# A change to a kernel

A Trainium2 kernel in raw Bass. Each change is traced through the code before it is run; then its result is given, and at the end why.

## The inputs

From the reference program:

~~~python
D_MODEL = 1024
BATCH = 1
SEQ = 256
DEPTH = 4
CHUNK = 64
N_MIXERS = 3
HEAD_DIM = 64
N_HEADS = D_MODEL // HEAD_DIM
D_FF = -(-8 * D_MODEL // (3 * 256)) * 256
RMS_EPS = 1e-6
ROPE_THETA = 10000.0
RW_DECAY_LORA = max(32, int(round(1.8 * D_MODEL ** 0.5 / 32)) * 32)
RW_AAA_LORA = max(32, int(round(1.8 * D_MODEL ** 0.5 / 32)) * 32)
RW_MV_LORA = max(32, int(round(1.3 * D_MODEL ** 0.5 / 32)) * 32)
RW_GATE_LORA = max(32, int(round(0.6 * D_MODEL ** 0.8 / 32)) * 32)
RW_GN_EPS = HEAD_DIM * 1e-5
SB_QBLOCK = 128
DS_TOPK_MAX = 256
DS_IDX_HEADS = 8
DS_IDX_DIM = 64
DS_QBLOCK = CHUNK
DS_IN_WIDTH = 3 * D_MODEL + DS_IDX_HEADS * DS_IDX_DIM + DS_IDX_DIM + DS_IDX_HEADS
N_RWKV = (DEPTH + 2) // 3
N_SB = (DEPTH + 1) // 3
N_DSA = DEPTH // 3
DEPTH_2 = 2
GRID_W = 64
CTX_LEN = 256
EPS = 1e-6
N_MOD = 9
D_FF_2 = 2816
CONV_A_W = 256
CONV_A_K = 3
SGU_W = 256
SGU_GROUPS = 4
SGU_GROUP_W = SGU_W // SGU_GROUPS
CHUNK_2 = 128
DA_HEADS = 4
DA_HEAD_DIM = 64
CONF_W = 256
def setup_inputs(seed=0):
    out = dict(first_inputs(seed))
    for name, value in second_inputs(seed + 1).items():
        if name != "x":
            out[name + "_2"] = value
    return out
def setup_inputs(seed=0):
    import zlib
    import numpy as np
    out = dict(_drawn_inputs(seed))
    spreads = {}
    factors = {'norm_mix': 3.098,
     'norm_ffn': 3.861,
     'rw_w1': 8.0,
     'rw_w2': 8.0,
     'rw_a0': 3.478,
     'rw_v0': 8.0,
     'rw_v1': 3.573,
     'rw_v2': 3.525,
     'rw_k_k': 5.325,
     'rw_k_a': 3.224,
     'rw_ln_w': 7.197,
     'rw_ln_b': 7.513,
     'ds_q_norm': 8.0,
     'ds_k_norm': 8.0,
     'norm_g_2': 4.588,
     'sgu_b_2': 56.1,
     'lam_p_2': 3.077,
     'subln_g_2': 200.0,
     'conf_db_2': 64.0,
     'conf_ln_g_2': 200.0,
     'conf_ln_b_2': 200.0,
     'final_g_2': 23.686}
    for name, (base, spread) in spreads.items():
        noise = np.random.default_rng([zlib.crc32(name.encode()), seed]).standard_normal(out[name].shape)
        drawn = base * np.exp(spread * noise) if base else spread * noise
        out[name] = jnp.asarray(drawn.astype(out[name].dtype))
    for name, factor in factors.items():
        out[name] = (out[name] * factor).astype(out[name].dtype)
    return out
~~~

## The kernel

This version passes the check below. Parts that the changes do not touch are left out, as marked.

~~~python
from contextlib import ExitStack, contextmanager
import numpy as np
import concourse.bass as bass
import concourse.mybir as mybir
F32 = mybir.dt.float32
F32R = mybir.dt.float32r
ACT = mybir.ActivationFunctionType
ALU = mybir.AluOpType
AX_X = mybir.AxisListType.X
P = 128
S = 256
TT = S // P
D = 1024
C = D // P
H = 16
DH = 64
# ... lines 17 to 25 left out
GN_EPS = DH * 1e-5
# ... lines 27 to 30 left out
RING = 4
KPAN = 8
D2 = 2
N_MOD = 9
# ... lines 35 to 57 left out
    def after(self, eng, sem, n=1):
        have = self.at(eng, sem) + n
        self.start(eng, sem, have)
        if (sem, name_of(eng)) in self.turns:
            i, per = self.turns[sem, name_of(eng)]
            assert have > 0
            return i * per + have
        return have if have > 0 else None
# ... lines 66 to 72 left out
        for sem, k in per.items():
# ... lines 74 to 77 left out
    def __init__(self, name, steps, panels, tokens_out=False, direct=False, by_chunk=False):
        self.name, self.steps, self.panels = name, steps, panels
# ... lines 80 to 93 left out
    return Projection(name, C, [(w, 0, 0, 1, 0, operand)], by_chunk=True)
# ... lines 95 to 133 left out
    for lv in range(6):
# ... lines 135 to 139 left out
    at, cols, n = {}, [], 0
    for name, a in parts.items():
        a = np.asarray(a, np.float32)
        at[name] = (n, a.shape[1])
# ... lines 144 to 147 left out
    rows, at, n = [], {}, 0
# ... lines 149 to 151 left out
        at[name] = n
# ... lines 153 to 156 left out
    rows, at, n = [], {}, 0
    for name, k in (("conv_a_w_2", CA_K * D2), ("conf_dw_2", CF_K * D2), ("conf_db_2", D2),
                    ("conf_ln_g_2", D2), ("conf_ln_b_2", D2)):
        at[name] = n
# ... lines 161 to 163 left out
def build(nc, a, out, CONST_AT):
# ... lines 165 to 171 left out
    with ExitStack() as ctx:
        place = [-(-nc.sbuf_base // 64) * 64]
        def sb(name, cols, dt=F32, at=None):
            off = place[0] if at is None else at
            t = nc.alloc_sbuf_tensor_at(name, [P, cols], dt, offset=off)
            if at is None:
                place[0] += -(-cols * 4 // 64) * 64
            return t
        def sem(name):
            return ctx.enter_context(nc.semaphore(name))
        def v3(t, n=S):
            return t[:, :].rearrange("p (c t) -> p c t", t=n)
        SLOT = KPAN * P
        AW = S + 64
        raw = [sb(f"raw{i}", SLOT) for i in range(RING)]
        whi = [sb(f"whi{i}", SLOT, F32R) for i in range(RING)]
        wlo = [sb(f"wlo{i}", SLOT, F32R) for i in range(RING)]
        ada_raw = [sb(f"ada_raw{i}", SLOT, at=place[0] - (2 * RING - i) * SLOT * 4) for i in range(2 * RING)]
        X = sb("X", C * S)
        CTX = sb("CTX", C * S)
        place[0] += 192
        a_at = place[0]
        AH, AL = sb("AH", C * AW, F32R), sb("AL", C * S, F32R)
        VEC = sb("VEC", C * AW, at=a_at)
        place[0] += 64
        cst = sb("cst", sum(n for _, n in CONST_AT.values()))
# ... lines 198 to 204 stand in the diff
        hid = sb("hid", S)
        place[0] += (64 - place[0]) % 256
        w_at = []
        W = []
# ... lines 209 to 213 left out
        OUTH = sb("OUTH", C * S, F32R, at=w_at[7])
        OUTL = sb("OUTL", C * S, F32R, at=w_at[8])
# ... lines 216 to 224 left out
        bank = [ctx.enter_context(nc.psum_tensor(f"bank{i}", [P, 512], F32)) for i in range(8)]
        def const(name):
            o, n = CONST_AT[name]
            return cst[:, o:o + n]
        VEC_v, VEC2_v = v3(VEC, AW)[:, :, AW - NV:AW], v3(VEC2, NV2)
        def vec(name, row, c):
            return VEC_v[:, c, VAT[name] + row:VAT[name] + row + 1]
# ... lines 232 to 234 left out
        after, repeat = counts.after, counts.repeat
        const_landed = sem("const_landed")
        rows_landed = sem("rows_landed")
        x_rows_landed = sem("x_rows_landed")
        rows2_landed = sem("rows2_landed")
        const_rest_landed = sem("const_rest_landed")
# ... lines 241 to 246 stand in the diff
        ada_landed = [sem(f"ada_landed{i}") for i in range((ADA_SETS - 1) * RING)]
        hi_ready = sem("hi_ready")
        lo_ready = sem("lo_ready")
        panels_done = sem("panels_done")
        bank_free = sem("bank_free")
        operand_ready = sem("operand_ready")
# ... lines 253 to 266 left out
        dve_step = sem("dve_step")
        act_step = sem("act_step")
        out_landed = sem("out_landed")
        head_in = sem("head_in")
        head_sums = sem("head_sums")
        head_taken = sem("head_taken")
        root_ready = sem("root_ready")
# ... lines 274 to 277 left out
        lora_taken = sem("lora_taken")
# ... lines 279 to 317 left out
        hi_part = sem("hi_part")
# ... lines 319 to 349 left out
        OUT = (v3(OUTH), v3(OUTL))
        HID = (v3(HH), v3(HL))
        BR = (v3(BRH), v3(BRL))
        G = {}
# ... lines 354 to 364 left out
        for layer in range(DEPTH):
# ... lines 366 to 429 left out
        def load_panel(sp, g, s, slot, k=0):
# ... lines 431 to 462 left out
        def sp_panels(sp, name):
# ... lines 464 to 466 left out
            def step(s, j):
                for k in range(g.pps):
                    slot = (g.p0 + j * g.pps + k) % RING
# ... lines 470 to 478 left out
        def pool_panels(pool, name):
            g = G[name]
            def step(s, j):
                for k, (_, _, _, nk, _, _) in enumerate(g.panels):
                    slot = (g.p0 + j * g.pps + k) % RING
# ... lines 484 to 488 left out
        def act_round(act, g, q):
            slot, n = (g.p0 + q) % RING, g.panels[q % g.pps][3] * g.width
            act.wait_ge(raw_landed[slot], after(act, raw_landed[slot], 16))
            act.activation(whi[slot][:, 0:n], raw[slot][:, 0:n], ACT.Copy).then_inc(hi_ready, 1)
# ... lines 493 to 533 left out
        def act_high_parts(act, name, until):
            f = FFN[name]
            for c in range(high_made[0], until):
# ... lines 537 to 549 left out
                if c == C - 1:
                    act.activation(SQLAST[:, :], xc, ACT.Square).then_inc(last_square, 1)
            high_made[0] = max(high_made[0], until)
        def dve_low_parts(dve, name, until):
            only_squares = FFN[name].gain is None
            for c in range(low_made[0], min(until, C - 1) if only_squares else until):
                dve.wait_ge(hi_part, after(dve, hi_part))
                if not only_squares:
                    dve.tensor_tensor(AL_v[:, c, :], SCALED, AH_v[:, c, 0:S], ALU.subtract).then_inc(operand_ready, 1)
                if c == 0:
                    dve.tensor_copy(SQSUM[:, :], SQUARE).then_inc(scaled_taken, 1)
                elif c < C - 1:
                    done = scaled_taken if c < C - 2 else partial_squares
                    dve.wait_ge(scaled_taken, after(dve, scaled_taken))
                    dve.tensor_tensor(SQSUM[:, :], SQUARE, SQSUM[:, :], ALU.add).then_inc(done, 1)
# ... lines 565 to 589 left out
        def act_squares(act, x, until):
            for c in range(squared[0], until):
                o = slice(c * S, (c + 1) * S)
                act.activation(W[8][:, o], x[:, o], ACT.Square).then_inc(squares_ready, 1)
            squared[0] = max(squared[0], until)
        def pe_panels(pe, name, fills=1, by_hand=False, chunked=False, chunk_ready=operand_ready, after_first=None):
            g = G[name]
            known = [0]
            if not chunked:
                pe.wait_ge(operand_ready, after(pe, operand_ready, fills))
# ... lines 600 to 603 left out
            def tokens_step(s, j):
                for k, (_, _, k0, nk, _, (oh, ol)) in enumerate(g.panels):
                    slot = (g.p0 + j * g.pps + k) % RING
                    pe.wait_ge(lo_ready, after(pe, lo_ready))
                    for tt in range(TT):
                        if k == 0:
                            free_bank()
                        ps = bank[(g.t0 + j * g.tiles + tt) % RING][:, 0:g.width]
                        for c in range(nk):
                            wh, wl = (t[slot][:, c * g.width:(c + 1) * g.width] for t in (whi, wlo))
# ... lines 614 to 617 left out
                    mm.then_inc(panels_done, 1)
            def step(s, j):
# ... lines 620 to 622 left out
                for k, (_, _, k0, nk, tile, (oh, ol)) in enumerate(g.panels):
                    slot = (g.p0 + j * g.pps + k) % RING
                    ps = bank[(g.t0 + j * g.tiles + tile) % RING]
                    if tile not in started:
                        free_bank()
                    pe.wait_ge(lo_ready, after(pe, lo_ready))
                    last_panel = tile not in [x[4] for x in g.panels[k + 1:]]
                    for c in range(nk):
                        if chunked and isinstance(s, int) and s == 0 and k0 + c == known[0]:
                            pe.wait_ge(chunk_ready, after(pe, chunk_ready))
                            known[0] += 1
                        wh, wl = (t[slot][:, c * P:(c + 1) * P] for t in (whi, wlo))
                        for n, (w, o) in enumerate(((wh, oh), (wh, ol), (wl, oh))):
                            mm = pe.matmul(ps[:, 0:o.shape[2]], w, o[:, k0 + c, :], start=tile not in started and c == n == 0,
                                           stop=last_panel and c == nk - 1 and n == 2)
                    started.add(tile)
                    mm.then_inc(panels_done, 1)
                    if after_first and isinstance(s, int) and s == k == 0:
                        after_first()
            if by_hand:
# ... lines 643 to 648 stand in the diff
                dve.wait_ge(panels_done, after(dve, panels_done, g.pps))
                take(s, j, [bank[(g.t0 + j * g.tiles + t) % RING] for t in range(g.tiles)])
            if by_hand:
                return lambda s: step(s, s % g.body)
            steps_of(dve, g, {panels_done: g.body * g.pps, **{k: v * g.body for k, v in (per or {}).items()}}, step)
            dve.wait_ge(bank_free, tiles_of(name))
        def take_copy(dve, dst, scale=None):
            def take(s, j, banks):
                o = dst[:, bass.ds(s * S, S)]
                if scale is None:
                    dve.tensor_copy(o, banks[0][:, 0:S]).then_inc(bank_free, 1)
                else:
                    dve.tensor_scalar(o, banks[0][:, 0:S], scale, None, ALU.mult).then_inc(bank_free, 1)
# ... lines 662 to 667 left out
        def take_residual(dve, x, gate=None):
            def take(s, j, banks):
                o = x[:, bass.ds(s * S, S)]
                if gate is None:
                    dve.tensor_tensor(o, o, banks[0][:, 0:S], ALU.add).then_inc(bank_free, 1)
                else:
                    dve.scalar_tensor_tensor(o, banks[0][:, 0:S], gate[:, bass.ds(s, 1)], o,
                                                          ALU.mult, ALU.add).then_inc(bank_free, 1)
            return take
        def split(dve, src, dst=None):
            hi, lo = dst or A
            n = src.shape[1] // S
            src = src[:, :].rearrange("p (c t) -> p c t", t=S)
            dve.tensor_copy(hi[:, 0:n], src).then_inc(dve_step, 1)
            dve.wait_ge(dve_step, after(dve, dve_step))
            dve.tensor_tensor(lo[:, 0:n], src, hi[:, 0:n], ALU.subtract).then_inc(operand_ready, 1)
            dve.wait_ge(operand_ready, after(dve, operand_ready))
        def act_norm(act, x, h=None, shift=None):
# ... lines 686 to 688 left out
            act.activation(STD[:, :], bank[4][:, 0:S], ACT.Sqrt, bias=eps[:, 0:1], scale=1.0 / D).then_inc(std_ready, 1)
            if h is None:
                return
            for c in range(C):
                o, i = AH_v[:, c, 0:S], h[:, c * S:(c + 1) * S]
                act.wait_ge(h_ready, after(act, h_ready))
                if shift:
                    act.activation(o, i, ACT.Identity, bias=shift(c)).then_inc(hi_part, 1)
                else:
                    act.activation(o, i, ACT.Copy).then_inc(hi_part, 1)
# ... lines 699 to 703 left out
        def dve_norm(dve, x, gain, h, shift=None, to_operand=True):
# ... lines 705 to 707 left out
            def rest(c):
                o = slice(c * S, (c + 1) * S)
                dve.wait_ge(h_ready, after(dve, h_ready))
                dve.wait_ge(hi_part, after(dve, hi_part))
# ... lines 712 to 715 left out
                op.then_inc(operand_ready, 1)
# ... lines 717 to 723 left out
            if to_operand:
                rest(C - 2)
                rest(C - 1)
                dve.wait_ge(operand_ready, after(dve, operand_ready, C))
# ... lines 728 to 738 left out
        def act_ffn(act, name):
# ... lines 740 to 742 left out
            def gate(s, j, k):
                if k == 0 and isinstance(s, int) and s == 0:
                    act.wait_ge(sums_ready, after(act, sums_ready))
                    act.activation(STD[:, :], bank[4][:, 0:S], ACT.Sqrt, bias=eps[:, 0:1], scale=1.0 / D).then_inc(std_ready, 1)
# ... lines 747 to 763 left out
        def pe_ffn_down(pe, name, by_hand=False):
            return pe_panels(pe, f"{name}.down", chunked=True, chunk_ready=hidden_ready, by_hand=by_hand)
        def dve_ffn(dve, name):
# ... lines 767 to 769 left out
            dve.wait_ge(operand_ready, after(dve, operand_ready, C))
# ... lines 771 to 775 left out
            def step(s, j):
                banks = [bank[(g.t0 + j * g.tiles + t) % RING] for t in range(g.tiles)]
                b = j % 2
                dve.wait_ge(panels_done, after(dve, panels_done))
# ... lines 780 to 782 left out
                dve.wait_ge(panels_done, after(dve, panels_done))
# ... lines 784 to 797 left out
                dve.tensor_tensor(HL[:, o], hidden, HH[:, o], ALU.subtract).then_inc(hidden_ready, 1)
# ... lines 799 to 802 left out
        def pe_heads(pe, mat, src, chunks=C, first=4):
            pe.wait_ge(head_in, after(pe, head_in))
            for c in range(chunks):
                mm = pe.matmul(bank[first + c // 2][:, (c % 2) * S:(c % 2 + 1) * S], mat, src[:, c * S:(c + 1) * S],
                               start=True, stop=True)
                if c % 2 or c == chunks - 1:
                    mm.then_inc(head_sums, 1)
        def dve_heads(dve, take, chunks=C, first=4):
            for c in range(0, chunks, 2):
                dve.wait_ge(head_sums, after(dve, head_sums))
                n = min(2, chunks - c) * S
                op = take(slice(c * S, c * S + n), bank[first + c // 2][:, 0:n])
            return op
        def act_inverse_root(act, t):
            act.activation(t, t, ACT.Ln).then_inc(act_step, 1)
            act.wait_ge(act_step, after(act, act_step))
            act.activation(t, t, ACT.Exp, scale=-0.5).then_inc(root_ready, 1)
        offset = sb("offset", 4)
        RW_H, RW_D, RW_XA, RW_XB, RW_R, RW_K, RW_A, RW_CUM, RW_G = W[0], W[1], W[2], CTX, W[3], W[4], W[6], W[7], W[8]
        RW_Q, RW_P, RW_B, RW_C, RW_Y, RW_BONUS = W[3], W[0], W[1], W[4], W[6], W[2]
# ... lines 823 to 829 left out
        KK_MIN = 1e-24
        HALF = [slice(h * Q4 // 2, (h + 1) * Q4 // 2) for h in range(2)]
        INV_BANKS = [(bank[0], bank[1], bank[2]), (bank[3], bank[4], bank[6])]
        OUT_BANKS, STATE_BANKS = (bank[5], bank[4]), (bank[2], bank[6])
# ... lines 834 to 839 stand in the diff
        def rw_values(layer):
            return VF if layer == 0 else W[5]
        def lora_parts(layer):
            parts = [("w", RW_XB, lw1, L_W), ("a", RW_XB, la1, L_A)]
# ... lines 844 to 858 left out
        def pe_lora(pe, part, first=False):
            name, x, w1, n = part
            pe.wait_ge(lora_in, after(pe, lora_in))
            if not first:
                pe.wait_ge(lora_taken, after(pe, lora_taken, 4))
# ... lines 864 to 875 left out
            for t in range(C):
                if t >= 4:
                    pe.wait_ge(lora_taken, after(pe, lora_taken))
# ... lines 879 to 889 left out
        def act_lora(act, part, j):
# ... lines 891 to 903 left out
            for t in range(C):
# ... lines 905 to 911 left out
                op.then_inc(lora_taken, 1)
# ... lines 913 to 918 left out
        def act_entry(act, layer):
            if layer:
# ... lines 921 to 923 left out
                act.activation(STD[:, :], bank[4][:, 0:S], ACT.Sqrt, bias=eps[:, 0:1], scale=1.0 / D).then_inc(std_ready, 1)
            tile = act_panels(act, f"rw{layer}.r", by_hand=True)
            def high(c):
                act.wait_ge(mixed_ready, after(act, mixed_ready))
                act.activation(AH_v[:, c, 0:S], rw_mixed(c), ACT.Copy).then_inc(hi_part, 1)
# ... lines 929 to 940 left out
        def pe_entry(pe, layer):
# ... lines 942 to 944 left out
            oh, ol = g.panels[0][5]
            assert g.t0 % RING == 0
            pe.wait_ge(x_ready if layer == 0 else bank_free, 4 if layer == 0 else g.t0)
            counts.start(pe, bank_free, g.t0 + g.n_tiles - RING)
            for k in range(C):
                slot = (g.p0 + k) % RING
                pe.wait_ge(lo_ready, after(pe, lo_ready))
                pe.wait_ge(operand_ready, after(pe, operand_ready))
                for t in range(C):
                    ps = bank[t // 2][:, (t % 2) * S:(t % 2 + 1) * S]
                    wh, wl = (w[slot][:, t * P:(t + 1) * P] for w in (whi, wlo))
# ... lines 956 to 958 left out
                mm.then_inc(panels_done, 1)
        def dve_entry(dve, layer):
# ... lines 961 to 970 left out
            for i in range(C + 2):
# ... lines 972 to 976 left out
                if 1 <= i <= C:
# ... lines 978 to 980 left out
                    dve.tensor_tensor(RW_D[:, o + 1:o + S], rw_h(c)[:, 0:S - 1], RW_H[:, o + 1:o + S],
                                      ALU.subtract).then_inc(dve_step, 1)
                    dve.wait_ge(dve_step, after(dve, dve_step))
                    if c >= 2:
                        dve.wait_ge(operand_ready, after(dve, operand_ready))
                    dve.scalar_tensor_tensor(rw_mixed(c), RW_D[:, o:o + S], vec("rw_mix", 2 * layer, c), rw_h(c),
                                             ALU.mult, ALU.add).then_inc(mixed_ready, 1)
                if i >= 2:
                    c = i - 2
                    dve.wait_ge(hi_part, after(dve, hi_part))
                    dve.tensor_tensor(AL_v[:, c, :], rw_mixed(c), AH_v[:, c, 0:S], ALU.subtract).then_inc(operand_ready, 1)
            dve.wait_ge(mixed_ready, after(dve, mixed_ready, 2))
            dve.wait_ge(operand_ready, after(dve, operand_ready, 2))
        def dve_take_r(dve, layer):
            dve.wait_ge(panels_done, after(dve, panels_done, C))
            for b in range(RING):
                dve.tensor_copy(RW_R[:, b * 2 * S:(b + 1) * 2 * S], bank[b][:, :]).then_inc(bank_free, 2)
            dve.wait_ge(bank_free, tiles_of(f"rw{layer}.r"))
        def act_rwkv(act, layer):
# ... lines 1000 to 1005 left out
            act_panels(act, f"rw{layer}.k")
            act_lora(act, parts[1], j)
            act_panels(act, f"rw{layer}.v")
            for part in parts[2:]:
                act_lora(act, part, j)
            act.wait_ge(head_taken, after(act, head_taken))
            act_inverse_root(act, RW_BONUS[:, :])
            act.wait_ge(decay_ready, after(act, decay_ready))
            act.activation(RW_CUM[:, :], RW_XB[:, :], ACT.Exp, scale=-DECAY).then_inc(exp_ready, 1)
            act.activation(RW_XB[:, :], RW_XB[:, :], ACT.Exp, scale=DECAY).then_inc(exp_ready, 1)
            act_ada_rows(act, bank[0], ADA_FIRST)
            act_ada_place(act, layer // 3, bank[0], 0, ADA_FIRST)
            for ch in range(NCH):
                for k, t in enumerate((VT, BT, CT)):
                    act.wait_ge(turned_ready, after(act, turned_ready))
                    act.activation(t, bank[5 + k % 2][:, :], ACT.Copy).then_inc(turned_taken, 1)
                act.wait_ge(rhs_ready, after(act, rhs_ready))
                act.activation(RHS, bank[3][:, :], ACT.Copy).then_inc(rhs_taken, 1)
                for lv in range(1, 6):
# ... lines 1025 to 1041 stand in the diff
                group, quarter = ada_panel_of(rnd, j)
                row = group if group < ADA_FIRST else (group - ADA_FIRST) % RING
                data, landed = ada_slot(rnd, j)
                if half == 0:
                    pe.wait_ge(landed, after(pe, landed, 16))
                c = quarter * (ADA_ROWS // P) + half
                mm = pe.matmul(ps[32 * row:32 * row + 32, :], cond[:, 32 * c:32 * c + 32], data[:, half * ADA_N:(half + 1) * ADA_N],
# ... lines 1049 to 1051 left out
        def pe_ada_turn(pe, ps, groups):
            n = 32 * groups
            pe.wait_ge(ada_rows, after(pe, ada_rows))
            for k in range(ADA_N // P):
                mm = pe.transpose(ps[:, k * P:k * P + n], ada_tok[0:n, k * P:(k + 1) * P], const("ident")[0:n, 0:n])
            mm.then_inc(ada_turned, 1)
        def act_ada_rows(act, ps, groups):
            act.wait_ge(direct_used, after(act, direct_used, RING * groups))
            act.activation(ada_tok[0:32 * groups, :], ps[0:32 * groups, :], ACT.Copy).then_inc(ada_rows, 1)
        def act_ada_place(act, l, ps, first, groups):
# ... lines 1062 to 1067 left out
        def pe_ada_start(pe, layer):
            for slot in range(RING):
                counts.start(pe, raw_landed[slot], 16 * G[f"ada{layer // 3}"].p0 // RING)
            pe.wait_ge(bank_free, tiles_of(f"rw{layer}.v"))
# ... lines 1072 to 1075 left out
        def pe_scan(pe, layer):
# ... lines 1077 to 1081 left out
            def fill():
                ch, v = visits[0] // VISITS, visits[0] % VISITS
# ... lines 1084 to 1093 left out
            for ch in range(NCH):
# ... lines 1095 to 1141 left out
                for h in range(2):
# ... lines 1143 to 1150 left out
                    if ch < NCH - 1:
# ... lines 1152 to 1158 left out
        def pe_rwkv(pe, layer):
# ... lines 1160 to 1165 left out
            pe_panels(pe, f"rw{layer}.k")
            pe_lora(pe, parts[1])
            pe_panels(pe, f"rw{layer}.v")
            for part in parts[2:]:
                pe_lora(pe, part)
            pe.wait_ge(lora_taken, after(pe, lora_taken, 4))
            if layer == 0:
                pe.wait_ge(const_rest_landed, after(pe, const_rest_landed, 16))
            pe_heads(pe, const("headones"), RW_D)
# ... lines 1175 to 1183 stand in the diff
                                         const(mask).unsqueeze(1).to_broadcast([P, dst.shape[1] // DH, DH]), ALU.mult)
            def eye_minus(t):
                v = t.rearrange("p (c t) -> p c t", t=DH)
                return dve.scalar_tensor_tensor(v, v, -1.0, const("eye64").unsqueeze(1).to_broadcast([P, C, DH]),
                                                ALU.mult, ALU.add)
            wend = WEND[:, :].rearrange("p (c n) -> p c n", n=NCH)
            for ch in range(NCH):
                for k, (dst, mask) in enumerate(((N_, "before"), (L_, "below"), (GCP, "before"), (GBQ, "upto"), (GCQ, "upto"))):
# ... lines 1192 to 1203 left out
                for lv in range(1, 6):
                    for h, banks in zip(HALF, INV_BANKS):
                        dve.wait_ge(inv_off, after(dve, inv_off))
                        last = dve.tensor_tensor(IY[:, h], IY[:, h], banks[1][:, h], ALU.subtract)
                        if lv < 5:
                            dve.tensor_tensor(IX[:, h], IX[:, h], banks[2][:, h], ALU.subtract)
# ... lines 1210 to 1221 stand in the diff
                        dve.tensor_tensor(STATE[:, h], STATE[:, h], src, ALU.add).then_inc(dve_step, 1)
                        dve.wait_ge(dve_step, after(dve, dve_step))
                        src = STATE[:, h]
# ... lines 1225 to 1232 stand in the diff
            dve_entry(dve, layer)
            def mixed(k, dst):
                for c in range(C):
                    cs = slice(c * S, (c + 1) * S)
                    op = dve.scalar_tensor_tensor(dst[:, cs], RW_D[:, cs], vec("rw_mix", 6 * j + k, c), RW_H[:, cs],
                                                  ALU.mult, ALU.add)
# ... lines 1239 to 1246 left out
            split(dve, RW_XA)
# ... lines 1248 to 1263 left out
            dve.wait_ge(lora_taken, after(dve, lora_taken, 16))
            if layer:
                dve.wait_ge(lora_mid, after(dve, lora_mid))
                dve.wait_ge(lora_taken, after(dve, lora_taken, 8))
                dve.tensor_tensor(RW_D[:, :], VF[:, :], V[:, :], ALU.subtract).then_inc(dve_step, 1)
                dve.wait_ge(dve_step, after(dve, dve_step))
                dve.tensor_tensor(RW_D[:, :], RW_D[:, :], RW_XA[:, :], ALU.mult).then_inc(dve_step, 1)
# ... lines 1271 to 1275 left out
            dve.tensor_tensor(b[:, :], kk[:, :], kk[:, :], ALU.mult).then_inc(head_in, 1)
            dve.wait_ge(head_in, after(dve, head_in))
            t = RW_BONUS
            dve.scalar_tensor_tensor(v3(t), v3(RW_A), -1.0, vec_b("rw_k_a", j), ALU.add, ALU.mult).then_inc(dve_step, 1)
            dve.wait_ge(dve_step, after(dve, dve_step))
            dve.scalar_tensor_tensor(RW_K[:, :], t[:, :], 1.0, RW_K[:, :], ALU.add, ALU.mult).then_inc(dve_step, 1)
            dve.wait_ge(dve_step, after(dve, dve_step))
            dve_heads(dve, lambda s, ps: dve.tensor_scalar(t[:, s], ps, KK_MIN, None, ALU.max)).then_inc(head_taken, 1)
            dve.wait_ge(head_taken, after(dve, head_taken))
# ... lines 1285 to 1287 left out
            for c in range(C):
                cs = slice(c * S, (c + 1) * S)
                op = dve.tensor_tensor_scan(RW_XB[:, cs], const("carry"), RW_CUM[:, cs], 0.0, ALU.mult, ALU.add)
# ... lines 1291 to 1294 left out
            dve.tensor_tensor(v3(b), v3(b), vec_b("rw_r_k", j), ALU.mult).then_inc(head_in, 1)
            dve.wait_ge(head_in, after(dve, head_in))
            dve.wait_ge(root_ready, after(dve, root_ready))
            dve.tensor_tensor(kk[:, :], kk[:, :], t[:, :], ALU.mult).then_inc(dve_step, 1)
            dve.wait_ge(dve_step, after(dve, dve_step))
            dve_heads(dve, lambda s, ps: dve.tensor_tensor(t[:, s], ps, V[:, s], ALU.mult))
# ... lines 1301 to 1305 left out
            dve.tensor_copy(WEND[:, :].unsqueeze(2), g64[1][:, :, CHUNK - 1:CHUNK])
            dve.tensor_tensor(RW_Q[:, :], RW_R[:, :], RW_CUM[:, :], ALU.mult)
            dve.wait_ge(exp_ready, after(dve, exp_ready))
            dve.tensor_tensor(RW_C[:, :], RW_K[:, :], RW_XB[:, :], ALU.mult)
# ... lines 1310 to 1338 stand in the diff
        def slots(t, n=4):
            return [t[:, k * HS:(k + 1) * HS] for k in range(n)]
        SB_AT = [sum(S - j * P for j in range(st)) for st in range(TT + 1)]
        SB_N = SB_AT[TT]
# ... lines 1343 to 1347 left out
        SB_BANK = (4, 5, 2, 3)
        def head_rows(hd):
            return slice(DH * (hd % 2), DH * (hd % 2) + DH), hd // 2
        def pe_sb(pe):
            pe_norm(pe)
            for n in "qkv":
                pe_panels(pe, f"sb.{n}", fills=0, chunked=n == "q")
# ... lines 1355 to 1385 left out
            pairs = [(hd, hd + 1) for hd in range(0, H, 2)]
# ... lines 1387 to 1404 left out
        def act_sb(act):
# ... lines 1406 to 1408 left out
            pairs = [(hd, hd + 1) for hd in range(0, H, 2)]
            def softplus(pair_):
                for hd in pair_:
                    act.wait_ge(z_ready, after(act, z_ready))
                    act.activation(SB_SP[hd % 4], bank[SB_BANK[hd % 4]][:, 0:SB_N], ACT.Abs).then_inc(act_step, 1)
                for hd in pair_:
                    act.wait_ge(act_step, after(act, act_step))
                    act.activation(SB_SP[hd % 4], SB_SP[hd % 4], ACT.Exp, scale=-1.0).then_inc(act_step, 1)
                for hd in pair_:
                    act.wait_ge(act_step, after(act, act_step))
                    act.activation(SB_SP[hd % 4], SB_SP[hd % 4], ACT.Ln, bias=1.0).then_inc(exps_ready, 1)
            softplus(pairs[0])
            for g, pair_ in enumerate(pairs):
                if g + 1 < len(pairs):
                    softplus(pairs[g + 1])
                for hd in pair_:
                    act.wait_ge(logit_ready, after(act, logit_ready))
                    act.activation(SB_LOG[hd % 8], SB_LOG[hd % 8], ACT.Exp).then_inc(att_raw, 1)
# ... lines 1427 to 1429 left out
        def dve_sb(dve, layer):
# ... lines 1431 to 1434 left out
            def masked(hd):
                b = hd % 4
                dve.wait_ge(exps_ready, after(dve, exps_ready))
                ps = bank[SB_BANK[b]][:, 0:SB_N]
                dve.scalar_tensor_tensor(SB_SP[b], ps, 0.0, SB_SP[b], ALU.max, ALU.add).then_inc(dve_step, 1)
                dve.wait_ge(dve_step, after(dve, dve_step))
                dve.tensor_tensor(SB_MASKED[b], SB_SP[b], const("earlier"), ALU.mult).then_inc(later_in, 1)
# ... lines 1442 to 1451 left out
                dve.tensor_tensor(o, o, const("earlier"), ALU.mult).then_inc(att_ready, 1)
# ... lines 1453 to 1456 left out
            pairs = [(hd, hd + 1) for hd in range(0, H, 2)]
# ... lines 1458 to 1769 left out
        def sp_setup(sp):
            sp.dma_start(cst[:, 0:IDENT], a["const"][:, 0:IDENT]).then_inc(const_landed, 16)
# ... lines 1772 to 1784 left out
        def sp_const_rest(sp):
            sp.dma_start(cst[:, IDENT:], a["const"][:, IDENT:]).then_inc(const_rest_landed, 16)
# ... lines 1787 to 1794 left out
        def pe_setup(pe):
# ... lines 1796 to 1799 left out
            for c in range(C):
                mm = pe.transpose(bank[6][:, c * NV:(c + 1) * NV], ROWS[0:NV, c * P:(c + 1) * P], const("ident")[0:NV, 0:NV])
# ... lines 1802 to 1806 left out
        def pe_small_tables(pe):
            pe.wait_ge(rows2_landed, after(pe, rows2_landed, 16 * N_TABLES))
            for c in range(2):
                pe.transpose(bank[5][:, c * NV2:(c + 1) * NV2], ROWS2[0:NV2, c * P:(c + 1) * P], const("ident")[0:NV2, 0:NV2])
            pe.transpose(bank[5][:, 2 * NV2:2 * NV2 + 12], ROWS3[0:12, :], const("ident")[0:12, 0:12]).then_inc(vec_turned, 1)
            pe.wait_ge(vec_ready, after(pe, vec_ready, 2))
        def dve_turn_in(dve, dst, quarters=((0, 0), (1, 1), (2, 2), (3, 3))):
            for k, b in quarters:
                dve.wait_ge(x_turned, after(dve, x_turned))
                dve.tensor_copy(dst[:, k * 2 * S:(k + 1) * 2 * S], bank[b][:, :]).then_inc(x_ready, 1)
                dve.wait_ge(x_ready, after(dve, x_ready))
# ... lines 1818 to 1823 stand in the diff
            dve_turn_in(dve, X, ((0, 0), (1, 1)))
            dve.wait_ge(const_landed, after(dve, const_landed, 16))
            dve.wait_ge(std_ready, after(dve, std_ready))
            dve.reciprocal(X_INV, X_SUMS).then_inc(dve_step, 1)
            dve.wait_ge(dve_step, after(dve, dve_step))
            for tt in range(TT):
                op = dve.tensor_scalar(STD[:, tt * P:(tt + 1) * P], const("ident"), X_INV[:, tt:tt + 1], None, ALU.mult)
# ... lines 1831 to 1840 left out
        def act_setup(act):
            act.wait_ge(x_rows_landed, after(act, x_rows_landed, 16))
            for tt in range(TT):
                op = act.activation(W[3][:, tt * D:(tt + 1) * D], XROWS[:, tt * D:(tt + 1) * D], ACT.Square,
                                    accum_out=X_SUMS[:, tt:tt + 1])
            op.then_inc(act_step, 1)
            act.wait_ge(act_step, after(act, act_step))
            act.wait_ge(consts_set, after(act, consts_set))
            act.activation(X_SUMS, X_SUMS, ACT.Sqrt, bias=eps[:, 0:1], scale=1.0 / D).then_inc(std_ready, 1)
# ... lines 1850 to 1879 left out
        def act_lambda(act):
            act.wait_ge(lam_sums, after(act, lam_sums))
            act.activation(LAM[:, 0:2], bank[6][:, 0:2], ACT.Exp).then_inc(lam_exp, 1)
        def pe_lambda(pe):
            pe.wait_ge(lam_in, after(pe, lam_in))
            pe.matmul(bank[6][:, 0:2], const("headones"), LAM[:, 2:4], start=True, stop=True).then_inc(lam_sums, 1)
# ... lines 1886 to 1889 left out
        def dve_lambda_out(dve, l):
            dve.wait_ge(lam_exp, after(dve, lam_exp))
            dve.tensor_tensor(LAM[:, 4:5], LAM[:, 1:2], LAM[:, 0:1], ALU.subtract).then_inc(dve_step, 1)
            dve.wait_ge(dve_step, after(dve, dve_step))
            dve.tensor_scalar(LAM[:, 5:6], LAM[:, 4:5], -lam_init[l], None, ALU.add).then_inc(dve_step, 1)
            dve.wait_ge(dve_step, after(dve, dve_step))
        def dve_modulation(dve, l):
# ... lines 1897 to 1899 left out
            bias = VEC_v[:, :, row:row + N_MOD].rearrange("p c n -> p n c")
            for k, s in enumerate("xc"):
                m = MOD[l, s]
                dve.tensor_tensor(m.rearrange("p (n c) -> p n c", c=C), b4[:, :, :, k], bias, ALU.add).then_inc(dve_step, 1)
                dve.wait_ge(dve_step, after(dve, dve_step))
                for n in range(3):
                    g = VAT["norm_g_2"] + 3 * l + n
                    dve.scalar_tensor_tensor(
                        GAIN[l, s][:, n * C:(n + 1) * C], m[:, (3 * n + 1) * C:(3 * n + 2) * C], 1.0,
                        VEC_v[:, :, g], ALU.add, ALU.mult).then_inc(dve_step, 1)
# ... lines 1910 to 1922 left out
        for layer in range(DEPTH):
# ... lines 1924 to 1971 left out
        DP = [[W[6][:, (2 * b + m) * HS:(2 * b + m + 1) * HS] for m in range(2)] for b in range(2)]
# ... lines 1973 to 2052 left out
        def act_diff(act, s):
            nk = S * len(keys_of(s))
            def powers(u):
                b = u % 2
                act.wait_ge(da_max, after(act, da_max))
                for m in range(2):
                    op = act.activation(DP[b][m][:, 0:nk], bank[4 + m][:, 0:nk], ACT.Exp, scale=DA_D ** -0.5,
                                        bias=da_top[:, 4 * b + m:4 * b + m + 1],
# ... lines 2061 to 2068 left out
        def dve_diff(dve, s):
# ... lines 2070 to 2080 left out
            def mix(u):
# ... lines 2082 to 2087 left out
                p0, p1 = (x[:, 0:nk] for x in DP[b])
# ... lines 2089 to 2533 left out
    table, at = constants()
# ... lines 2535 to 2542 left out
~~~

## The check

Each version is built for the chip and then run in the instruction-level simulator with its race detector on. The run must end, and the outputs must be finite and agree with the reference within bounds. A version can fail by a data race, a semaphore race, a deadlock, NaN or inf, wrong values, a read of memory that it has not written, or a refusal by the build. The simulator fills memory that was never written with NaN and refuses most reads of bytes that still belong to an earlier tile.

## Change 1, to the kernel above

~~~diff
--- before.py
+++ after.py
@@ -198,7 +198,7 @@
         VEC2 = sb("VEC2", 2 * NV2)
         VEC3 = sb("VEC3", 12)
         ones = sb("ones", P)
-        eps = sb("eps", 2)
+        eps = sb("eps", 3)
         STD = sb("STD", S)
         RSTD = sb("RSTD", S)
         silu = [sb(f"silu{i}", S) for i in range(2)]
@@ -241,6 +241,14 @@
         diag_ready = sem("diag_ready")
         rstd_ready = sem("rstd_ready")
         h_copied = sem("h_copied")
+        centre_made = sem("centre_made")
+        centred = sem("centred")
+        centred_taken = sem("centred_taken")
+        centre_squares = sem("centre_squares")
+        spread_ready = sem("spread_ready")
+        bonus_gated = sem("bonus_gated")
+        gate_scaled = sem("gate_scaled")
+        y_gated = sem("y_gated")
         mixed_ready = sem("mixed_ready")
         lora_landed = sem("lora_landed")
         raw_landed = [sem(f"raw_landed{i}") for i in range(RING)]
@@ -643,6 +651,21 @@
                 return lambda s: step(s, s % g.body)
             n = g.body * g.pps
             steps_of(pe, g, {bank_free: RING, lo_ready: n}, step, peel=chunked)
+        def pe_first_tiles(pe, name, n):
+            g = G[name]
+            oh, ol = g.panels[0][5]
+            pe.wait_ge(bank_free, after(pe, bank_free, n))
+            pe.wait_ge(lo_ready, after(pe, lo_ready, n))
+            for c in range(C):
+                pe.wait_ge(operand_ready, after(pe, operand_ready))
+                for s in range(n):
+                    slot = (g.p0 + s) % RING
+                    ps = bank[(g.t0 + s) % RING][:, 0:S]
+                    wh, wl = (w[slot][:, c * P:(c + 1) * P] for w in (whi, wlo))
+                    for k, (w, o) in enumerate(((wh, oh), (wh, ol), (wl, oh))):
+                        mm = pe.matmul(ps, w, o[:, c, :], start=c == k == 0, stop=c == C - 1 and k == 2)
+                    if c == C - 1:
+                        mm.then_inc(panels_done, 1)
         def dve_tiles(dve, name, take, per=None, by_hand=False):
             g = G[name]
             def step(s, j):
@@ -834,6 +857,9 @@
         ADA_BANK = bank[7]
         VISITS = 1 + 5 * 4 + 4
         ADA_VISITS = (0, 3, 6, 9, 12, 15, 18, 20)
+        CENTRE = sb("CENTRE", P, at=a_at)
+        CENTRED, SPREAD = bank[0:4], bank[4:8]
+        FIRST_TILES = 3
         cond = sb("cond", C * 32)
         ada_tok = sb("ada_tok", ADA_N, at=l_at + 7 * Q4 * 4)
         both = [sb(f"both{l}", N_MOD * C * 2) for l in range(D2)]
@@ -1025,17 +1051,43 @@
                     for h, banks in zip(HALF, INV_BANKS):
                         act.wait_ge(inv_half, after(act, inv_half))
                         act.activation(IT[:, h], banks[0][:, h], ACT.Copy).then_inc(inv_half_taken, 1)
+                    if ch == 1 and lv < 5:
+                        if lv == 1:
+                            act.wait_ge(bonus_gated, after(act, bonus_gated))
+                        for c in (2 * lv - 2, 2 * lv - 1):
+                            cs = slice(c * S, (c + 1) * S)
+                            op = act.activation(RW_G[:, cs], RW_G[:, cs], ACT.Copy, scale=vec("rw_ln_w", layer // 3, c))
+                        if lv == 4:
+                            op.then_inc(gate_scaled, 1)
                 act_ada_rows(act, ADA_BANK, 4)
                 for h, banks in zip(HALF, INV_BANKS):
                     act.wait_ge(sol_ready, after(act, sol_ready))
                     act.activation(SOL[:, h], banks[0][:, h], ACT.Copy, scale=-1.0).then_inc(sol_taken, 1)
                 act_ada_place(act, layer // 3, ADA_BANK, ADA_FIRST + 4 * ch, 4)
             out_panels = G[f"rw{layer}.out"]
+            pairs = [slice(2 * p * S, 2 * (p + 1) * S) for p in range(4)]
+            def squared_pair(p):
+                act.wait_ge(centred, after(act, centred))
+                act.activation(RW_B[:, pairs[p]], CENTRED[p][:, :], ACT.Square).then_inc(centre_squares, 1)
             for slot in range(RING):
                 counts.start(act, raw_landed[slot], 16 * out_panels.p0 // RING)
-                act_round(act, out_panels, slot)
-            act.wait_ge(head_taken, after(act, head_taken))
-            act_inverse_root(act, RW_Y[:, :])
+            act_round(act, out_panels, 0)
+            squared_pair(0)
+            squared_pair(1)
+            act_round(act, out_panels, 1)
+            squared_pair(2)
+            squared_pair(3)
+            act_round(act, out_panels, 2)
+            for p in range(4):
+                act.wait_ge(spread_ready, after(act, spread_ready))
+                act.activation(SPREAD[p][:, :], SPREAD[p][:, :], ACT.Ln, bias=eps[:, 2:3], scale=1.0 / DH).then_inc(act_step, 1)
+            act_round(act, out_panels, 3)
+            for p in range(4):
+                act.wait_ge(act_step, after(act, act_step))
+                act.activation(SPREAD[p][:, :], SPREAD[p][:, :], ACT.Exp, scale=-0.5).then_inc(root_ready, 1)
+            for p in range(4):
+                act.wait_ge(y_gated, after(act, y_gated))
+                act.activation(OUTH[:, pairs[p]], SPREAD[p][:, :], ACT.Copy).then_inc(hi_part, 1)
             act_panels(act, f"rw{layer}.out")
         def pe_ada_half(pe, rnd, half, ps):
             for j in range(RING):
@@ -1175,9 +1227,25 @@
             pe_heads(pe, const("headones"), RW_D)
             pe_ada_start(pe, layer)
             pe_scan(pe, layer)
-            pe_heads(pe, const("headones"), RW_Y)
-            pe_heads(pe, const("headones"), RW_D)
-            pe_panels(pe, f"rw{layer}.out")
+            pe.wait_ge(centre_made, after(pe, centre_made))
+            for p in range(4):
+                if p % 2 == 0:
+                    pe.wait_ge(head_in, after(pe, head_in))
+                for c in range(2):
+                    cs = slice((2 * p + c) * S, (2 * p + c + 1) * S)
+                    mm = pe.matmul(CENTRED[p][:, c * S:(c + 1) * S], CENTRE[:, :], RW_Y[:, cs], start=True, stop=True)
+                mm.then_inc(centred, 1)
+            for p in range(4):
+                pe.wait_ge(centre_squares, after(pe, centre_squares))
+                for c in range(2):
+                    cs = slice((2 * p + c) * S, (2 * p + c + 1) * S)
+                    mm = pe.matmul(SPREAD[p][:, c * S:(c + 1) * S], const("headones"), RW_B[:, cs], start=True, stop=True)
+                mm.then_inc(spread_ready, 1)
+            pe.wait_ge(centred_taken, after(pe, centred_taken, 4))
+            pe_first_tiles(pe, f"rw{layer}.out", FIRST_TILES)
+            tile = pe_panels(pe, f"rw{layer}.out", by_hand=True, chunked=True)
+            for s in range(FIRST_TILES, C):
+                tile(s)
         def dve_scan(dve, layer):
             def masked(dst, src, mask):
                 return dve.tensor_tensor(dst.rearrange("p (c t) -> p c t", t=DH), src.rearrange("p (c t) -> p c t", t=DH),
@@ -1210,12 +1278,26 @@
                             last = masked(LOFF[:, h], L_[:, h], f"lower{lv + 1}")
                         last.then_inc(inv_taken, 1)
                         dve.wait_ge(inv_taken, after(dve, inv_taken))
+                    if ch == 0 and lv < 5:
+                        if lv == 1:
+                            dve.wait_ge(lora_taken, after(dve, lora_taken, 8))
+                        for c in (2 * lv - 2, 2 * lv - 1):
+                            cs = slice(c * S, (c + 1) * S)
+                            op = dve.scalar_tensor_tensor(RW_BONUS[:, cs], RW_BONUS[:, cs], vec("rw_ln_b", layer // 3, c),
+                                                          RW_G[:, cs], ALU.add, ALU.mult)
+                        if lv == 4:
+                            op.then_inc(bonus_gated, 1)
+                            dve.wait_ge(bonus_gated, after(dve, bonus_gated))
+                    elif ch == 0:
+                        dve.scalar_tensor_tensor(CENTRE[:, :], const("headones"), -1.0 / DH, const("ident"),
+                                                 ALU.mult, ALU.add).then_inc(centre_made, 1)
                 for k, h in enumerate(HALF):
                     dve.wait_ge(chunk_out, after(dve, chunk_out))
                     cs = slice(k * C // 2, (k + 1) * C // 2)
                     y = dve.tensor_copy(v3(RW_Y)[:, cs, ch * CHUNK:(ch + 1) * CHUNK],
                                         OUT_BANKS[k][:, h].rearrange("p (c t) -> p c t", t=CHUNK))
                     if ch == NCH - 1:
+                        y.then_inc(head_in, 1)
                         continue
                     src = STATE_BANKS[k][:, h]
                     if ch:
@@ -1225,8 +1307,7 @@
                     dve.tensor_tensor(STATE[:, h].rearrange("p (c t) -> p c t", t=DH), src.rearrange("p (c t) -> p c t", t=DH),
                                       wend[:, cs, ch:ch + 1].to_broadcast([P, C // 2, DH]), ALU.mult).then_inc(state_ready, 1)
                     dve.wait_ge(state_ready, after(dve, state_ready))
-            y.then_inc(head_in, 1)
-            dve.wait_ge(head_in, after(dve, head_in))
+            dve.wait_ge(head_in, after(dve, head_in, 2))
         def dve_rwkv(dve, layer):
             j = layer // 3
             V = rw_values(layer)
@@ -1310,29 +1391,25 @@
             dve.tensor_tensor(b[:, :], b[:, :], RW_XB[:, :], ALU.mult).then_inc(scan_in, 1)
             dve.wait_ge(scan_in, after(dve, scan_in))
             dve_scan(dve, layer)
-            y, yc = RW_Y, RW_P
-            dve_heads(dve, lambda s, ps: dve.scalar_tensor_tensor(
-                yc[:, s], ps, -1.0 / DH, y[:, s], ALU.mult, ALU.add)).then_inc(dve_step, 1)
-            dve.wait_ge(dve_step, after(dve, dve_step))
-            dve.tensor_tensor(b[:, :], yc[:, :], yc[:, :], ALU.mult).then_inc(head_in, 1)
-            dve.wait_ge(head_in, after(dve, head_in))
-            dve_heads(dve, lambda s, ps: dve.tensor_scalar(y[:, s], ps, 1.0 / DH, GN_EPS, ALU.mult, ALU.add)).then_inc(head_taken, 1)
-            dve.wait_ge(head_taken, after(dve, head_taken))
-            dve.wait_ge(root_ready, after(dve, root_ready))
-            dve.tensor_tensor(yc[:, :], yc[:, :], y[:, :], ALU.mult).then_inc(dve_step, 1)
-            dve.wait_ge(dve_step, after(dve, dve_step))
-            dve.wait_ge(lora_taken, after(dve, lora_taken, 8))
-            for c in range(C):
-                cs = slice(c * S, (c + 1) * S)
-                op = dve.scalar_tensor_tensor(yc[:, cs], yc[:, cs], vec("rw_ln_w", j, c), RW_BONUS[:, cs], ALU.mult, ALU.add)
-            op.then_inc(dve_step, 1)
-            dve.wait_ge(dve_step, after(dve, dve_step))
-            for c in range(C):
-                cs = slice(c * S, (c + 1) * S)
-                op = dve.scalar_tensor_tensor(yc[:, cs], yc[:, cs], vec("rw_ln_b", j, c), RW_G[:, cs], ALU.add, ALU.mult)
-            op.then_inc(dve_step, 1)
-            dve.wait_ge(dve_step, after(dve, dve_step))
-            split(dve, yc, OUT)
+            yc = RW_P
+            pairs = [slice(2 * p * S, 2 * (p + 1) * S) for p in range(4)]
+            dve.wait_ge(gate_scaled, after(dve, gate_scaled))
+            for p in range(4):
+                dve.wait_ge(centred, after(dve, centred))
+                dve.tensor_tensor(yc[:, pairs[p]], CENTRED[p][:, :], RW_G[:, pairs[p]], ALU.mult).then_inc(centred_taken, 1)
+            dve.wait_ge(centred_taken, after(dve, centred_taken, 4))
+            def low(p):
+                dve.wait_ge(hi_part, after(dve, hi_part))
+                dve.tensor_tensor(OUTL[:, pairs[p]], SPREAD[p][:, :], OUTH[:, pairs[p]], ALU.subtract).then_inc(operand_ready, 2)
+            for p in range(4):
+                dve.wait_ge(root_ready, after(dve, root_ready))
+                dve.tensor_tensor(SPREAD[p][:, :], SPREAD[p][:, :], yc[:, pairs[p]], ALU.mult).then_inc(dve_step, 1)
+                dve.wait_ge(dve_step, after(dve, dve_step))
+                dve.tensor_tensor(SPREAD[p][:, :], SPREAD[p][:, :], RW_BONUS[:, pairs[p]], ALU.add).then_inc(y_gated, 1)
+                if p:
+                    low(p - 1)
+            low(3)
+            dve.wait_ge(operand_ready, after(dve, operand_ready, 8))
             dve_residual(dve, f"rw{layer}.out", X)
         Q_, K_, VT_, O_ = W[3], W[4], W[5], W[6]
         HS = TT * S
@@ -1818,6 +1895,7 @@
         X_SUMS, X_INV = offset[:, 0:TT], offset[:, TT:2 * TT]
         def dve_setup(dve):
             dve.memset(eps[:, 0:1], EPS)
+            dve.memset(eps[:, 2:3], GN_EPS)
             dve.memset(cond[:, :], 0.0)
             dve.memset(ones[:, :], 1.0).then_inc(consts_set, 1)
             dve.wait_ge(consts_set, after(dve, consts_set))
~~~

### Trace

1. The hunks in order.
- `eps` grows to 3 columns; the size still rounds to 64 bytes.
- Eight new semaphores, `centre_made` to `y_gated`.
- `pe_first_tiles`: three out tiles run chunk-outer; waits on `bank_free`, `lo_ready`, `operand_ready`; increments `panels_done`.
- `CENTRE` is [128,128] F32 at `a_at`; `CENTRED` is banks 0 to 3, `SPREAD` banks 4 to 7.
- ACT: scales `RW_G` by `rw_ln_w` at `ch == 1`; squares `CENTRED[p]` into `RW_B`; Ln and Exp in place on `SPREAD[p]`; copies it to `OUTH`.
- PE: centring matmuls, spread matmuls, then the out projection.
- `dve_scan`: gates `RW_BONUS` and builds `CENTRE` at `ch == 0`; `head_in` is incremented per half.
- `dve_rwkv`: new tail reads `CENTRED`, updates `SPREAD`, writes `OUTL`.
- `dve_setup`: memset of `eps[:, 2:3]`.

2. `eps`. The memset precedes `dve.memset(ones...).then_inc(consts_set, 1)`, as the `EPS` one does, and ACT waits on `consts_set` in `act_setup`. Column 2 is written before the Ln reads it.

3. Algebra. The old result is (yc·inv·w + bonus + b)·g. The new one is inv·(yc·(g·w)) + (bonus + b)·g. The bonus term needs the unscaled gate: DVE reads `RW_G` for chunks 0 to 7 at lv 1 to 4 and increments `bonus_gated` on the last; ACT waits on it before scaling. `CENTRE` = ident − headones/64 is symmetric, so `lhsT.T @ rhs` gives y minus its head mean. Ln(sum/64 + GN_EPS), then Exp with −0.5, is the inverse root. The values agree.

4. `CENTRE` placement. It covers bytes 0 to 511 from `a_at`. `VEC` shares that base, but `VEC_v` takes columns `AW - NV:AW` of each 320-column chunk. If NV is at most 64, chunk 0 of it starts at column 256 or later, past `CENTRE`. The bytes alias `AH` chunk 0, whose readers, the `rw.v` panels, end before the scan through `bank_free`. Whether the LoRA or scan buffers also sit there is in lines left out. The builder's treatment of an F32 tensor over F32R bytes matches `VEC` over `AH`; nothing printed refuses it.

5. `head_in`. At the last chunk DVE increments once for each k. PE waits at p = 0 (half k = 0, chunks 0 to 3) and p = 2 (chunks 4 to 7). Pair p reads chunks 2p and 2p+1, so coverage fits. DVE advances by 2. The old code also had two increments, one after the scan and one after the squares, so totals hold. Banks 0 to 3 are written after the first increment only. Bank 3 was read by ACT for `RHS` and `SOL`, and bank 0 for `SOL`; the PE waits on `sol_taken` are in lines left out. The second half's DVE copy reads `bank[4]`, and `SPREAD[0]` is written there after the p = 2 wait on `head_in`, which closes it.

6. Removed waits. `head_taken` loses one increment and one ACT wait together with one DVE wait. `head_sums` loses two PE rounds and two DVE rounds. `root_ready` goes from 1 to 4 on both sides. `lora_taken` by 8 moves into the scan, still once per layer. The counts balance.

7. Readers of `CENTRED[p]`. PE increments `centred` once per pair: 1, 2, 3, 4 in layer 0. Two engines wait on it.
- ACT: `act.wait_ge(centred, after(act, centred))`, then `act.activation(RW_B[:, pairs[p]], CENTRED[p][:, :], ACT.Square)`.
- DVE: `dve.wait_ge(centred, after(dve, centred))`, then `dve.tensor_tensor(yc[:, pairs[p]], CENTRED[p][:, :], RW_G[:, pairs[p]], ALU.mult)`.

Both read all 512 columns and all 128 partitions of the same bank. Is one ordered after the other?

8. Trip p = 0. DVE has waited on `head_in`, `gate_scaled` and `centred >= 1`. `gate_scaled` comes from ACT at `ch == 1`, long before the Square. ACT has waited on `raw_landed[0]` in `act_round` and on `centred >= 1`. DVE never waits on `centre_squares`; ACT never waits on `centred_taken`, which only PE and DVE wait on. The same holds for p = 1, 2 and 3 with values 2, 3 and 4. Both engines are released onto bank p by one increment, and DVE is idle at that point, so it starts at once.

9. The Trainium skill, "PSUM — Partial Sum Buffer", states that any two different engines on one bank and quadrant at once raise a collision error, a ScalarE read against a VectorE read included, and that colliding readers get wrong data. The check lists a PSUM bank conflict under data races. The four pairs of reads in steps 7 and 8 are unordered on every schedule. This is a fault.

10. `SPREAD` chain. PE writes bank 4+p after `centre_squares`; Ln waits `spread_ready`; Exp waits `act_step` p+1; DVE waits `root_ready`, then `dve_step` between its two in-place operations; the ACT copy waits `y_gated`; `low` waits `hi_part`. Each access to a bank follows the previous one. The DVE operations take one PSUM input and write fp32, which is legal. Bank 7 was last read by `act_ada_place`, issued before the Square that increments `centre_squares`; the same page calls the ScalarE queue strict FIFO. Bank 5 was read by the first-half copy, covered by `head_in`.

11. `OUTH` and `OUTL`. `OUTL` lies at `w_at[8]`, over `RW_G`. `low(0)` writes it after `dve.wait_ge(centred_taken, ... 4)`, so all gate reads are complete. `OUTH` lies over `RW_CUM`; ACT writes it only after `y_gated`, which follows the scan's matmuls. `RW_B` and `RW_P` are overwritten after `centred`, which follows the scan's matmuls.

12. Out projection. PE waits `centred_taken` by 4 before reusing banks 0 to 3, and has passed all four `centre_squares` waits. Three tiles use three different banks, each with its own start flag. `operand_ready` steps by 2 per pair, 8 in all, and PE waits one at a time: chunk 0 needs +1, met by pair 0; chunk 2 needs +3, met by pair 1. `tile(s)` runs for s = 3 to 7, so the `s == 0` chunk wait never fires. Three panels plus ACT's fourth round fit `RING = 4`. What `act_panels` and `free_bank` count is in lines left out; `after(pe, bank_free, 3)` matches three calls only if each advances by one.

13. Weighing. The algebra, counts and the `SPREAD` chain close. No printed line gives a refusal by the build or a deadlock. The unordered ScalarE and VectorE reads of banks 0 to 3 are present on every schedule and first occur at the end of the layer 0 scan, on `bank[0]`. The forecast is a PSUM bank conflict reported as a data race. The remaining chance of a pass rests on the detector letting two reads go.

Verdict before the run: it fails with a data race (chance of passing: 25 in 100).

### Result

The version failed with a data race.

~~~text
PsumBankConflict: PSUM bank conflict (core 0): Activation READ(bank0) and the earlier DVE READ(bank0) both use PSUM bank 0, partitions 0-31, and nothing orders them: the earlier instruction is DVE instruction #323 and engine Activation is only synchronized with DVE instructions through #321.
Prior Instruction I-33802 : DVE TensorTensor wait:S[centred]>=1 out=[dt.float32@W0_84_set:[[2048, 128], [1, 512]]] in=[dt.float32@bank0_set:[[512, 128], [1, 512]], dt.float32@W8_92_set:[[2048, 128], [1, 512]]] op=AluOpType.mult  update:S[centred_taken]++1
Current Instruction I-6183 : ACT Activation wait:S[centred]>=1 out=[dt.float32@W1_85_set:[[2048, 128], [1, 512]]] in=[dt.float32@bank0_set:[[512, 128], [1, 512]], 0, 1, 0] func=ActivationFunctionType.Square  update:S[centre_squares]++1
~~~

## Trying a fix

Steps 7 to 9 of the trace already found this fault. The Activation `Square` reading bank0 (I-6183) and the DVE `TensorTensor` reading bank0 (I-33802, DVE #323) each wait only on `centred` >= 1; Activation is synchronized with DVE only through #321, so nothing orders the two reads.

~~~diff
--- before.py
+++ after.py
@@ -1068,5 +1068,5 @@
             pairs = [slice(2 * p * S, 2 * (p + 1) * S) for p in range(4)]
             def squared_pair(p):
-                act.wait_ge(centred, after(act, centred))
+                act.wait_ge(centred_taken, after(act, centred_taken))
                 act.activation(RW_B[:, pairs[p]], CENTRED[p][:, :], ACT.Square).then_inc(centre_squares, 1)
             for slot in range(RING):
~~~

DVE raises `centred_taken` as each read of `CENTRED[p]` completes, having waited on `centred`, so the Square for pair p now follows both the centring matmuls and the DVE read. ACT takes one of four increments per pair, so counts close. DVE's reads need only `gate_scaled` and `centred`, both supplied earlier, so no cycle forms. The remaining risk is a second fault hidden so far: the placement of `CENTRE`, bank reuse after the scan, or the left-out counts of `bank_free`. Chance of passing: 77 in 100.

The patched version passed the check.

The run confirms that the patch ends the reported conflict and that no second fault shows; it was not run on a chip. The patch cures the fault: each `Square` now follows DVE's read of the same bank. It gives up the overlap of these two reads for one pair, while DVE may still read pair p + 1 during the `Square` of pair p. In each such layer, ACT's four waits on `centred` become four waits on `centred_taken`, and the four increments that they count were already in change 1.

## Why change 1 failed

The rule that decides the case comes from the Trainium skill, "PSUM — Partial Sum Buffer": two different engines must not access one bank and quadrant at the same time, even if both only read. Before the change only DVE read these sums out of PSUM, through `dve_heads`, and ACT worked on `RW_Y`, which lies in SBUF.

A chip would be harmed too: that page reports a collision error and mostly wrong data when a ScalarE read and a VectorE read overlap on one bank and quadrant (not run on a chip here).

The trace in hindsight. Steps 7 to 9 decided it, and step 13 named `bank[0]`. Two sentences of the trace need correction, and neither changes the verdict. Step 9 says that the check lists a PSUM bank conflict under data races, but the check as printed does not mention one; only the result shows that it counts as a data race. Step 5 says that banks 0 to 3 are written after the first `head_in` increment only, but that holds for banks 0 and 1; PE waits on `head_in` again at p = 2, so banks 2 and 3 are written after both increments. The result settles step 13's doubt: the detector does flag two reads. The patched version differs in one wait, so the open points of step 4 (`CENTRE` aliasing, NV), step 5 (`sol_taken` waits) and step 12 (`act_panels`, `free_bank` counts) raise no failure in the simulator. Those three steps rested on left-out lines, and step 4 on an assumed bound for NV. The trace named no second fault.

To carry over. When a change lets ScalarE and VectorE both access one bank and quadrant of PSUM, even only to read, check that waits order one access after the completion of the other, directly or through a third engine. A shared wait on the producer's semaphore orders each reader after the matmul but not against the other.
